# A change to a kernel

A Trainium2 kernel in raw Bass. Each change is traced through the code before it is run; then its result is given, and at the end why.

## The inputs

From the reference program:

~~~python
D_MODEL = 1024
BATCH = 1
SEQ = 256
DEPTH = 1
ROPE_THETA = 10000.0
NORM_EPS = 1e-6
Q_BLOCK = 128
MLA_HEADS = 8
MLA_NOPE_DIM = 64
MLA_ROPE_DIM = 32
MLA_QK_DIM = MLA_NOPE_DIM + MLA_ROPE_DIM
MLA_V_DIM = 64
MLA_Q_LORA = 768
MLA_KV_LORA = 256
MLA_WIDTH = MLA_HEADS * MLA_V_DIM
DIFF_HEADS = 4
DIFF_HEAD_DIM = 64
DIFF_V_DIM = 2 * DIFF_HEAD_DIM
DIFF_WIDTH = DIFF_HEADS * DIFF_V_DIM
N_BRANCHES = 2
IN_WIDTH = MLA_Q_LORA + MLA_KV_LORA + MLA_ROPE_DIM + 3 * DIFF_WIDTH + N_BRANCHES * D_MODEL
N_EXPERTS = 32
TOP_K = 4
D_EXPERT = D_MODEL
SWIGLU_ALPHA = 1.702
SWIGLU_LIMIT = 7.0
kernel_name = 'hybrid_mla_diffattn_gated_moe'
~~~

The reference program's inputs, by name, type and shape:

~~~text
x: float32 [1, 256, 1024]
attn_norm: float32 [1, 1024]
w_in: float32 [1, 1024, 4640]
mla_q_lat_norm: float32 [1, 768]
mla_kv_lat_norm: float32 [1, 256]
mla_w_uq: float32 [1, 768, 768]
mla_w_ukv: float32 [1, 256, 1024]
mla_q_norm: float32 [1, 96]
mla_k_norm: float32 [1, 96]
diff_q_norm: float32 [1, 64]
diff_k_norm: float32 [1, 64]
diff_lambda_q1: float32 [1, 64]
diff_lambda_k1: float32 [1, 64]
diff_lambda_q2: float32 [1, 64]
diff_lambda_k2: float32 [1, 64]
diff_subln: float32 [1, 128]
w_branch_mla: float32 [1, 512, 1024]
w_branch_diff: float32 [1, 512, 1024]
w_out: float32 [1, 1024, 1024]
ffn_norm: float32 [1, 1024]
w_router: float32 [1, 1024, 32]
b_router: float32 [1, 32]
w_mlp1: float32 [1, 32, 1024, 2048]
b_mlp1: float32 [1, 32, 2048]
w_mlp2: float32 [1, 32, 1024, 1024]
b_mlp2: float32 [1, 32, 1024]
~~~

## The kernel

This version passes the check below. Parts that the changes do not touch are left out, as marked.

~~~python
import math
from contextlib import ExitStack
import numpy as np
import concourse.bass as bass
from concourse import mybir
F32 = mybir.dt.float32
F32R = mybir.dt.float32r
I32 = mybir.dt.int32
ALU = mybir.AluOpType
ACT = mybir.ActivationFunctionType
AX = mybir.AxisListType
P = 128
SEQ, D = 256, 1024
NM = SEQ // P
KD = D // P
EPS = 1e-6
HA, NOPE, ROPE_A, VA = 8, 64, 32, 64
QK_A = NOPE + ROPE_A
Q_LORA, KV_LORA = 768, 256
KQ, KKV = Q_LORA // P, KV_LORA // P
HD, DD = 4, 64
SUB, DV = 2 * HD, 2 * DD
WA, WD = HA * VA, HD * DV
LAMBDA_INIT = 0.8 - 0.6 * math.exp(-0.3 * 0)
E, TOP_K, F = 32, 4, D
# ... lines 26 to 28 left out
PAIRS = E // 2
# ... lines 30 to 33 left out
O_DK, O_DV, O_GATE = O_DQ + WD, O_DQ + 2 * WD, O_DQ + 3 * WD
KVW = KV_LORA + ROPE_A
HALF = 512
# ... lines 37 to 46 stand in the diff
QKA_ORDER = (0, 4, 1, 5, 2, 6, 3, 7)
SENTINEL = 3e38
# ... lines 49 to 62 left out
HEAD = head_chunks()
NHEAD = len(HEAD)
SPLIT = [n for n, c in enumerate(HEAD) if c[0] not in ("w_uq", "w_ukv")]
# ... lines 66 to 88 stand in the diff
            return ctx.enter_context(nc.sbuf_tensor(name, [parts, cols], dt))
        sems = {}
        def sem(name):
            if name not in sems:
                sems[name] = ctx.enter_context(nc.semaphore(name))
            return sems[name]
# ... lines 95 to 97 left out
        ring = sb("ring", RING * SLOT)
        feat_r = sb("feat_r", KD * SEQ)
# ... lines 100 to 132 stand in the diff
        onehot = qkT_r[:, hot_0:hot_0 + NM * P].rearrange("p (m e s) -> p m e s", m=NM, e=2)
        gated = qkT_r[:, hot_0 + NM * P:hot_0 + 2 * NM * P].rearrange("p (m e s) -> p m e s", m=NM, e=2)
# ... lines 135 to 145 left out
        ident, before, ones = sb("ident", P), sb("before", P), sb("ones", P)
        mask = sb("mask", 3 * P)
        iota = sb("iota", SLOTS)
        eye32 = sb("eye32", COLS, parts=E)
# ... lines 150 to 155 stand in the diff
        lam = sb("lam", 8)
        logit = sb("logit", NM * (E + 8))
        logit_v = v3(logit[:], NM)
# ... lines 159 to 164 left out
        weightT = sb("weightT", SEQ, parts=E)
        fullest = sb("fullest", 2)
        fullest_i = sb("fullest_i", 1, I32)
# ... lines 168 to 187 stand in the diff
        def gain(ap, n):
            return ap.rearrange("(a n) -> a n", a=1).broadcast_to([P, n])
        tab_v = tab.rearrange("p (m c) -> p m c", m=NM)
        def norm_rotate(eng, name, qk, m, n, width, r, gains, rot, tab0, tmp):
# ... lines 192 to 198 left out
            tt = eng.tensor_tensor
            tt(t4, t4, r.unsqueeze(2).broadcast_to([P, 2 * n, width]), ALU.mult).then_inc(sem(f"{name}_normed"), 1)
            eng.wait_ge(sem(f"{name}_normed"), m + 1)
            for i in range(2):
                g = gains[:, i * width:(i + 1) * width].unsqueeze(1).broadcast_to([P, n, width])
                tt(t4[:, i * n:(i + 1) * n], t4[:, i * n:(i + 1) * n], g, ALU.mult).then_inc(sem(f"{name}_scaled"), 1)
            eng.wait_ge(sem(f"{name}_scaled"), 2 * m + 2)
            for dst, x_, by in ((a, x1, cos), (b, x2, sin), (c, x2, cos), (d, x1, sin)):
                tt(dst, x_, by, ALU.mult).then_inc(sem(f"{name}_rotated"), 1)
            eng.wait_ge(sem(f"{name}_rotated"), 4 * m + 4)
            tt(x1, a, b, ALU.subtract).then_inc(sem(f"{name}_ready"), 1)
            tt(x2, c, d, ALU.add).then_inc(sem(f"{name}_ready"), 1)
# ... lines 211 to 219 stand in the diff
                if n == 6:
                    sp.dma_start(rows_sb[:], rows).then_inc(sem("small_landed"), 16)
# ... lines 222 to 259 stand in the diff
                m, c = i % 2, slice((i // 2) * HALF, (i // 2 + 1) * HALF)
                sp.wait_ge(sem("acc_added"), 4 * (PAIRS - 1) + i + 1)
# ... lines 262 to 267 stand in the diff
                            for i in range(2):
                                load_pair(i, 2 * j + i, r * (PAIRS // 2) + j)
                        sp.wait_ge(sem("rounds_added"), r)
                        for m in range(NM):
                            sp.dma_start(out[m * P:(m + 1) * P, :], acc[:, m]).then_inc(sem("stored"), 16)
                        sp.wait_ge(sem("stored"), 16 * 2 * NM + 16 * NM * r)
                        sp.sem_inc(sem("rounds_stored"), 1)
        @block.gpsimd
        def _(pool):
            pool.memset(ident[:], 0.0).then_inc(sem("const_set"), 1)
            pool.memset(before[:], 1.0).then_inc(sem("const_set"), 1)
            pool.memset(ones[:], 1.0).then_inc(sem("const_set"), 1)
            pool.memset(mask[:], 0.0).then_inc(sem("const_set"), 1)
            pool.memset(eye32[:], 0.0).then_inc(sem("const_set"), 1)
            pool.memset(eps[:], EPS).then_inc(sem("const_set"), 1)
            pool.memset(weight[:], 0.0).then_inc(sem("const_set"), 1)
            pool.memset(fold[:], 0.0).then_inc(sem("const_set"), 1)
            pool.wait_ge(sem("const_set"), 8)
# ... lines 286 to 305 left out
            for m in range(NM):
                r = rstd[:, 40 + HD * m:40 + HD * (m + 1)].unsqueeze(2).broadcast_to([P, HD, DV])
                pool.tensor_tensor(o_b[:, m], o_b[:, m], r, ALU.mult).then_inc(sem("ob_normed"), 1)
# ... lines 309 to 313 left out
        @block.tensor
        def _(pe):
# ... lines 316 to 328 stand in the diff
                        for left, right in ((0, hi), (0, lo), (1, hi)):
                            mm = pe.matmul(banks[m][:, 0:cols], featT[left][:, first + k, m * P:(m + 1) * P], right[:, k - k0, :],
                                           start=(k == 0 and left == 0 and right is hi),
                                           stop=(k == kmax - 1 and left == 1), skip_group_check=True)
                if ks[-1] == k0 + nk - 1 and ms[-1] == NM - 1:
                    mm.then_inc(ring_used, 1)
            def split_product(banks, chunks):
# ... lines 336 to 347 stand in the diff
                return bank[2 * (u % 4)], bank[2 * (u % 4) + 1]
# ... lines 349 to 358 stand in the diff
            for m in range(NM):
                b = unit(4 + m)
                pe.wait_ge(sem("lat_ready"), 2 * (m + 1))
                for k in range(KQ + KKV):
                    src = qlat[:, m, k * P:(k + 1) * P] if k < KQ else kvlat[:, m, (k - KQ) * P:(k - KQ + 1) * P]
# ... lines 364 to 396 left out
            def scores(s):
# ... lines 398 to 400 left out
                for m in range(NM):
                    if s < SUB:
                        lo = DD * (s % 2)
# ... lines 404 to 431 left out
                  .then_inc(sem("valued"), 1)
# ... lines 433 to 444 left out
                mm.then_inc(sem("o_turned"), 1)
# ... lines 446 to 480 left out
            probs_turn(HEADS - 1)
            o_b_turn(1)
# ... lines 483 to 489 stand in the diff
                for i in range(HD):
                    mm = turn(bank[2 + m][:, i * P:(i + 1) * P],
# ... lines 492 to 498 stand in the diff
                    for i in range(4):
                        k = 4 * h + i
                        mm = turn(bank[4 + 2 * h + m][:, i * P:(i + 1) * P], src[:, m, k * P:(k + 1) * P])
                    mm.then_inc(done, 1)
            split_product((bank[0], bank[1]), (chunk_index("w_ba", 0, 0),))
            split_part((bank[2], bank[3]), chunk_index("w_ba", 0, HALF), range(HD), (0,))
# ... lines 505 to 515 stand in the diff
                pe.wait_ge(sem("pick_ready"), j + 1)
# ... lines 517 to 561 left out
            def pair_arrive(i, cycle, c):
                if isinstance(cycle, int):
                    n = NHEAD + (2 * cycle + i) * JOB_CHUNKS + c
                    pe.wait_ge(landed[slot_of(n)], 16 * lap_of(n))
                else:
                    n = NHEAD + CYCLE + i * JOB_CHUNKS + c
                    pe.wait_ge(landed[slot_of(n)], 16 * (CYCLE // WIDE) * cycle + 16 * (lap_of(n) - CYCLE // WIDE))
                return slot(n)
# ... lines 570 to 573 left out
            def scatter(h, j, second):
                pe.wait_ge(sem(f"y_copied{h}"), j + 1)
                for m in range(NM):
                    if second:
                        pe.matmul(bank[2 * h + m][:], weightT[:, m * P:(m + 1) * P], b2_sb[:, h * HALF:(h + 1) * HALF],
# ... lines 579 to 587 stand in the diff
                    pe.wait_ge(sem("acc_added"), 4 * j - 2)
                    start_u(0, j)
                for f in range(2):
# ... lines 591 to 593 left out
                        start_u(1, j)
# ... lines 595 to 622 stand in the diff
                        for m in range(NM):
                            mm = turn(bank[2][:, m * P:(m + 1) * P], gated[:, m].rearrange("p e s -> p (e s)"))
                        mm.then_inc(sem("gated_turned"), 1)
                        if first:
                            weights_turn()
# ... lines 628 to 640 stand in the diff
                if first:
# ... lines 642 to 648 left out
            last = PAIRS // 2 - 1
            with pe.Fori(1, last) as j:
# ... lines 651 to 657 stand in the diff
                    with pe.If(most > r * SLOTS):
                        with pe.Fori(0, PAIRS // 2) as j:
                            pair(0, r * (PAIRS // 2) + j, ahead=False)
# ... lines 661 to 696 stand in the diff
                for m in range(NM):
# ... lines 698 to 709 left out
            act.activation(ssq[:, 4:6], ssq[:, 4:6], ACT.Sqrt, bias=eps[:], scale=1.0 / Q_LORA).then_inc(sem("lat_rooted"), 1)
            act.activation(ssq[:, 6:8], ssq[:, 6:8], ACT.Sqrt, bias=eps[:], scale=1.0 / KV_LORA).then_inc(sem("lat_rooted"), 1)
            split_hi(9)
            act.wait_ge(ring_used, chunk_index("w_in", 4, O_DQ) + 1)
# ... lines 714 to 760 left out
            for m in range(NM):
                act.activation(rstd[:, 16 * m + 8:16 * m + 24], ssq[:, 16 * m + 8:16 * m + 24], ACT.Sqrt, bias=eps[:],
                               scale=1.0 / QK_A).then_inc(sem("qka_rooted"), 1)
# ... lines 764 to 767 left out
                act.wait_ge(sem("o_turned"), i + 1)
                act.wait_ge(ring_used, chunk_index("w_bd", 0, 0))
                k = 4 * (i // 2)
                act.copy(featT[0][:, k:k + 4, (i % 2) * P:(i % 2 + 1) * P], v3(bank[i][:], 4)).then_inc(sem("featT_hi"), 1)
# ... lines 772 to 782 left out
                    act.wait_ge(sem("valued"), s - 1)
                act.copy(probsT[:, s % 2], bank[2 + s % 2][:, 0:3 * P]).then_inc(sem("probsT_copied"), 1)
            def gates_copy(s):
                if s % 4 == 3:
                    g = s // 4
                    act.wait_ge(ring_used, chunk_index("w_in", 4, O_GATE + g * HALF) + 1)
                    for m in range(NM):
                        act.activation(gates[:, m, g * HALF:(g + 1) * HALF], bank[6 + m][:], ACT.Copy,
                                       scale=rstd[:, m:m + 1]).then_inc(sem("gates_copied"), 1)
            act.wait_ge(sem("lat_ready"), 4)
            for lo, hi in ((0, SUB), (SUB, SUB + HA)):
# ... lines 794 to 798 left out
                for s in range(lo, hi + 1):
# ... lines 800 to 818 left out
                    if s == SUB + 3:
                        act.wait_ge(sem("ob_summed"), NM)
                        act.activation(ssq[:, 40:40 + 2 * HD], ssq[:, 40:40 + 2 * HD], ACT.Sqrt, bias=eps[:],
                                       scale=1.0 / DV).then_inc(sem("ob_rooted"), 1)
            act.wait_ge(sem("scores"), SUB + HA)
            act.dma_start(b1_sb, b1).then_inc(sem("bias_landed"), 16)
            act.dma_start(b2_sb, b2).then_inc(sem("bias_landed"), 16)
            act.wait_ge(sem("valued"), SUB + HA)
            act.dma_start(g_ffn, gain(ffn_norm, D)).then_inc(sem("ffn_gain_landed"), 16)
# ... lines 828 to 836 left out
            for i in range(4):
                h, m = i // 2, i % 2
                act.wait_ge(sem("merged_turned"), i + 1)
# ... lines 840 to 847 stand in the diff
                h, m = i // 2, i % 2
                act.wait_ge(sem("t_turned"), i + 1)
                act.copy(tT[:, 4 * h:4 * h + 4, m * P:(m + 1) * P], v3(bank[4 + i][:], 4)).then_inc(sem("tT_copied"), 1)
# ... lines 851 to 863 left out
            act.activation(ssq[:, 54:56], ssq[:, 54:56], ACT.Sqrt, bias=eps[:], scale=1.0 / D).then_inc(sem("h_rooted"), 1)
# ... lines 865 to 873 left out
                    act.copy(xT[:, 4 * i:4 * i + 4, :], v3(bank[b0 + i][:], 4)).then_inc(sem("xT_copied"), 1)
# ... lines 875 to 878 left out
            def pair(j, first=False, ahead=True, again=False):
                if again:
                    xT_copy(j, 6)
                for f in range(2):
                    act.wait_ge(sem(f"glu_ready{f}"), j + 1)
                    act.activation(sig[:, f], glu[:, f], ACT.Sigmoid, scale=ALPHA).then_inc(sem(f"sig_ready{f}"), 1)
                    act.wait_ge(sem(f"act_turned{f}"), j + 1)
                    act.wait_ge(ring_used, JOB_CHUNKS * j + NHEAD)
                    act.copy(aT[f], v3(bank[6 + f][:], 4)).then_inc(sem(f"aT_copied{f}"), 1)
                act.wait_ge(sem("gated_turned"), j + 1)
                if not first:
                    act.wait_ge(sem("scattered"), 4 * j)
                else:
                    act.wait_ge(sem("weights_turned"), 1)
                act.copy(gatedT, bank[2][:, 0:SEQ]).then_inc(sem("gatedT_copied"), 1)
                if first:
# ... lines 895 to 901 stand in the diff
                pair(j)
            pair(PAIRS - 1, ahead=False)
# ... lines 904 to 911 left out
        def _(dve):
            chain = [0]
            def link(ins):
                chain[0] += 1
                ins.then_inc(sem("dve_chain"), 1)
# ... lines 917 to 943 stand in the diff
                    dve.reciprocal(rstd[:, 0:NM], ssq[:, 0:NM]).then_inc(sem("x_inverted"), 1)
                split_lo(i)
            dve.wait_ge(sem("small_landed"), 16)
            link(tt(scratch_m[:, 0:2 * DD], lam_in[:, 0:2 * DD], lam_in[:, 2 * DD:], ALU.mult))
            dve.tensor_reduce(lam[:, 0:2], v3(scratch_m[:, 0:2 * DD], 2), AX.X, ALU.add).then_inc(sem("lambda_summed"), 1)
# ... lines 949 to 951 left out
            for m in range(NM):
                stt(qlat[:, m], qlat[:, m], rstd[:, 4 + m:5 + m], g_qlat, ALU.mult, ALU.mult).then_inc(sem("lat_ready"), 1)
# ... lines 954 to 972 left out
            def scale_mask(s):
# ... lines 974 to 976 left out
                scale = DD ** -0.5 if s < SUB else QK_A ** -0.5
# ... lines 978 to 986 left out
                dve.wait_ge(sem("valued"), s + 1)
# ... lines 988 to 1029 left out
            for s in range(SUB, SUB + HA + 1):
                if s < SUB + HA:
                    scale_mask(s)
                if s >= SUB + 1:
# ... lines 1034 to 1040 stand in the diff
            def gate(name, h, g0, b0):
                dve.wait_ge(ring_used, chunk_index(name, 0, h * HALF) + 1)
                for m in range(NM):
# ... lines 1044 to 1050 stand in the diff
            gate("w_bd", 1, D, 4)
            split_lo(24)
            for h in range(2):
                gate("w_ba", h, 0, 2 * h)
                dve.wait_ge(sem("branch_gated"), 6 + 2 * h)
                for m in range(NM):
                    c = slice(h * HALF, (h + 1) * HALF)
                    tt(merged[:, m, c], gates[:, m, c], gates[:, m, D + c.start:D + c.stop], ALU.add)\
                        .then_inc(sem("merged_ready"), 1)
# ... lines 1060 to 1066 stand in the diff
            dve.wait_ge(sem("merged_turned"), 4)
            for h in range(2):
                dve.wait_ge(ring_used, chunk_index("w_out", 4, h * HALF) + 1)
                c = slice(h * HALF, (h + 1) * HALF)
                for m in range(NM):
                    tt(acc[:, m, c], bank[2 * h + m][:], acc[:, m, c], ALU.add).then_inc(sem("h_ready"), 1)
                for m in range(NM):
                    dve.wait_ge(sem("h_ready"), 2 * h + m + 1)
                    tt(t_sb[:, m, c], acc[:, m, c], g_ffn[:, c], ALU.mult).then_inc(sem("hg_ready"), 1)
            dve.wait_ge(sem("h_squared"), 4)
            tt(ssq[:, 54:56], ssq[:, 50:52], ssq[:, 52:54], ALU.add).then_inc(sem("h_summed"), 1)
            dve.wait_ge(sem("partials"), 1)
            dve.tensor_copy(partial[:], bank[0][:, 0:SEQ]).then_inc(sem("partial_copied"), 1)
# ... lines 1080 to 1082 left out
            dve.wait_ge(sem("scores"), SUB + HA)
# ... lines 1084 to 1112 left out
            for m in range(NM):
                dve.wait_ge(sem("placed"), m + 1)
                ins = tt(onehot[:, m], iota_b, spread(place_v[:, m, 0:2]), ALU.is_equal)
            ins.then_inc(sem("onehot_ready"), 1)
            for m in range(NM):
# ... lines 1118 to 1121 left out
                ts(weight_v[:, m, 0:E], expd_v[:, m], grec[:, m:m + 1], None, ALU.mult).then_inc(sem("weights_ready"), 1)
            def onehots(j):
                for m in range(NM):
                    ins = tt(onehot[:, m], iota_b, spread(place_v[:, m, bass.ds(2 * j, 2)]), ALU.is_equal)
# ... lines 1126 to 1128 left out
            def pair(j, first=False):
                dve.wait_ge(sem("onehot_ready"), j + 1)
                if first:
                    dve.wait_ge(sem("weights_ready"), NM)
                else:
                    dve.wait_ge(sem("gated_turned"), j)
                for m in range(NM):
                    ins = tt(gated[:, m], onehot[:, m], spread(weight_v[:, m, bass.ds(2 * j, 2)]), ALU.mult)
                ins.then_inc(sem("gated_ready"), 1)
                dve.wait_ge(sem("gathered"), 2 * j + 2)
# ... lines 1139 to 1145 stand in the diff
                    ts(lin[:, f], bank[2 * f + 1][:], LIMIT, -LIMIT, ALU.min, ALU.max).then_inc(sem(f"lin_ready{f}"), 1)
                    dve.wait_ge(sem(f"glu_ready{f}"), j + 1)
                    dve.wait_ge(sem(f"lin_ready{f}"), 2 * j + 1)
                    stt(lin[:, f], lin[:, f], 1.0, glu[:, f], ALU.add, ALU.mult).then_inc(sem(f"lin_ready{f}"), 1)
                    dve.wait_ge(sem(f"lin_ready{f}"), 2 * j + 2)
                    dve.wait_ge(sem(f"sig_ready{f}"), j + 1)
                    tt(act_out[:, f], lin[:, f], sig[:, f], ALU.mult).then_inc(sem(f"act_ready{f}"), 1)
                picks(j + 1).then_inc(sem("pick_ready"), 1)
                if first:
                    dve.wait_ge(sem("counts"), 1)
                    link(dve.tensor_reduce(fullest[:, 0:1], bank[3][:, 0:E], AX.X, ALU.max))
                    dve.tensor_copy(fullest_i[:], fullest[:, 0:1]).then_inc(sem("counted"), 1)
                for h in range(2):
                    if h == 1:
                        dve.wait_ge(ring_used, JOB_CHUNKS * j + NHEAD + JOB_CHUNKS)
                        dve.tensor_copy(y_sb[:, HALF:], bank[5][:]).then_inc(sem("y_copied1"), 1)
                    for m in range(NM):
                        dve.wait_ge(sem("scattered"), 4 * j + 2 * h + m + 1)
                        a = acc[:, m, h * HALF:(h + 1) * HALF]
                        tt(a, bank[2 * h + m][:], a, ALU.add).then_inc(sem("acc_added"), 1)
# ... lines 1166 to 1178 left out
            with dve.If(most > SLOTS):
                with dve.Fori(1, ROUNDS) as r:
                    with dve.If(most > r * SLOTS):
# ... lines 1182 to 1186 left out
                        dve.sem_inc(sem("rounds_added"), 1)
TABLES = 5
ROW_PARTS = (NM * (ROPE_A + DD), 2 * DD, 2 * QK_A, 4 * DD, DV, E, KD * E)
def rope_tables():
    cols = []
# ... lines 1192 to 1197 left out
def head_weights(by_name):
    parts = []
    for name, k0, nk, c0, cols in HEAD:
        block = by_name[name][k0 * P:(k0 + nk) * P, c0:c0 + cols]
        parts.append(block.reshape(nk, P, cols).transpose(1, 0, 2).reshape(-1))
# ... lines 1203 to 1209 stand in the diff
                           a["diff_lambda_q2"], a["diff_lambda_k1"], a["diff_lambda_k2"], a["diff_subln"], a["b_router"]])
    w_rt = a["w_router"].reshape(KD, P, E).transpose(1, 0, 2).reshape(P, KD * E)
    return np.ascontiguousarray(np.concatenate([rope_tables(), np.broadcast_to(rows, (P, rows.size)), w_rt], axis=1))
def kernel(**inputs):
    import concourse.bacc as _bacc
# ... lines 1215 to 1221 stand in the diff
    laid["rows"] = row_params(a)
    arrays = {f"in_{name}": value for name, value in laid.items()}
# ... lines 1224 to 1228 left out
~~~

## The check

Each version is built for the chip and then run in the instruction-level simulator with its race detector on. The run must end, and the outputs must be finite and agree with the reference within bounds. A version can fail by a data race, a semaphore race, a deadlock, NaN or inf, wrong values, a read of memory that it has not written, or a refusal by the build. The simulator fills memory that was never written with NaN and refuses most reads of bytes that still belong to an earlier tile.

## Change 1, to the kernel above

~~~diff
--- before.py
+++ after.py
@@ -37,10 +37,14 @@
 RING, SLOT = 12, 2048
 HEAD_RING = 8
 BUFFERS = RING - 1 - HEAD_RING
-EXTRA = 4
-WIDE = RING + EXTRA
-ONCE = (12, 2, 4, 7)
-JOB_CHUNKS = 3 * KD
+DOUBLE = 2 * SLOT
+EXTRA = 2
+WIDE = RING // 2 + EXTRA
+ONCE = (3, 6)
+PIECES = 4
+WARM = 28
+FIRST = None
+JOB_CHUNKS = 3 * KD // 2
 CYCLE = 2 * JOB_CHUNKS
 assert CYCLE % WIDE == 0
 BIG = 1e30
@@ -66,23 +70,15 @@
 def ring_place(n):
     return n - NHEAD - sum(c < n - NHEAD for c in ONCE)
 def slot_of(n):
-    if n < NHEAD:
-        return n % HEAD_RING
     if n - NHEAD in ONCE:
         return WIDE + ONCE.index(n - NHEAD)
-    s = ring_place(n) % WIDE
-    if s < EXTRA:
-        return RING + s
-    return (NHEAD + s - EXTRA) % HEAD_RING if s < EXTRA + HEAD_RING else s - EXTRA
+    return ring_place(n) % WIDE
 def lap_of(n):
-    s = slot_of(n)
-    if s >= WIDE:
-        return 1
-    return sum(slot_of(i) == s for i in range(min(n + 1, NHEAD))) + (0 if n < NHEAD else ring_place(n) // WIDE + 1)
+    return 1 if n - NHEAD in ONCE else ring_place(n) // WIDE + 1
 HEAD_AT = [P * sum(nk * cols for _, _, nk, _, cols in HEAD[:n]) for n in range(NHEAD)]
 def chunk_index(matrix, k, c0):
     return next(n for n, (w, k0, nk, c, _) in enumerate(HEAD) if (w, c) == (matrix, c0) and k0 <= k < k0 + nk)
-def build(nc, x, attn_norm, q_lat_norm, kv_lat_norm, ffn_norm, b1, b2, head_w, expert_w, rows, out):
+def build(nc, x, x_turned, g_turned, q_lat_norm, kv_lat_norm, ffn_norm, b1, b2, head_w, expert_w, rows, out):
     ctx = ExitStack()
     with ctx:
         def sb(name, cols, dt=F32, parts=P):
@@ -100,33 +96,33 @@
         acc_r = sb("acc_r", NM * D)
         tok_r = sb("tok_r", NM * D)
         gate_r = sb("gate_r", NM * 2 * D)
-        lat_r = sb("lat_r", NM * (Q_LORA + KVW))
-        qkd_r = sb("qkd_r", NM * 2 * WD)
-        qka_r = sb("qka_r", NM * 2 * HA * QK_A)
-        v_r = sb("v_r", NM * (WD + WA))
-        latT_r = sb("latT_r", (KQ + KKV) * SEQ)
+        pool_r = sb("pool_r", 2 * SLOT + NM * (2 * HA * QK_A + Q_LORA + KVW))
+        latT_r, v_r = pool_r[:, 0:SLOT], pool_r[:, SLOT:2 * SLOT]
+        lat_0 = 2 * SLOT + NM * 2 * HA * QK_A
+        qka_r, lat_r = pool_r[:, 2 * SLOT:lat_0], pool_r[:, lat_0:]
         qkT_r = sb("qkT_r", 2 * HA * SEQ)
-        soft_r = sb("soft_r", 6 * 384)
+        late_r = sb("late_r", NM * 2 * WD + 6 * 384)
+        qkd_r, soft_r = late_r[:, 0:NM * 2 * WD], late_r[:, NM * 2 * WD:]
         v3 = lambda t, a: t.rearrange("p (a b) -> p a b", a=a)
         acc = v3(acc_r[:], NM)
-        xn = v3(tok_r[:], NM)
+        xn, xT_raw = v3(tok_r[:], NM), v3(tok_r[:], KD)
         featT = v3(feat_s[:], KD), v3(ring_s[:, (RING - 1) * SLOT:RING * SLOT], KD)
         gates = v3(gate_r[:], NM)
-        g_attn, g_qlat, g_kvlat = gate_r[:, 0:D], gate_r[:, D:D + Q_LORA], gate_r[:, D + Q_LORA:D + Q_LORA + KV_LORA]
+        g_qlat, g_kvlat = gate_r[:, D:D + Q_LORA], gate_r[:, D + Q_LORA:D + Q_LORA + KV_LORA]
         qlat, kvlat = v3(lat_r[:, 0:NM * Q_LORA], NM), v3(lat_r[:, NM * Q_LORA:], NM)
         o_a = lat_r[:, 0:NM * WA].rearrange("p (m h d) -> p m h d", m=NM, h=HA)
-        qkd = qkd_r[:].rearrange("p (m h d) -> p m h d", m=NM, h=2 * SUB)
-        qka = qka_r[:].rearrange("p (m h d) -> p m h d", m=NM, h=2 * HA)
+        qkd = qkd_r.rearrange("p (m h d) -> p m h d", m=NM, h=2 * SUB)
+        qka = qka_r.rearrange("p (m h d) -> p m h d", m=NM, h=2 * HA)
         dv, va = v3(v_r[:, 0:NM * WD], NM), v_r[:, NM * WD:].rearrange("p (m h d) -> p m h d", m=NM, h=HA)
-        latT = v3(latT_r[:], KQ + KKV)
-        o_raw = latT_r[:].rearrange("p (m h d) -> p m h d", m=NM, h=SUB)
+        latT = v3(latT_r, KQ + KKV)
+        o_raw = latT_r.rearrange("p (m h d) -> p m h d", m=NM, h=SUB)
         dqkT = v3(tok_r[:], SUB)
         qkaT = v3(qkT_r[:], 2 * HA)
         squares = qkT_r[:, 0:2 * HA * QK_A]
         o_b = qkd_r[:, 0:NM * WD].rearrange("p (m h d) -> p m h d", m=NM, h=HD)
         g_ffn = soft_r[:, 0:D]
         merged, t_sb, tT = xn, xn, v3(feat_r[:], KD)
-        soft = v3(soft_r[:], 6)
+        soft = v3(soft_r, 6)
         scored, probs, probsT = soft[:, 0:2], soft[:, 2:4], soft[:, 4:6]
         b1_sb, b2_sb = qkT_r[0:E, 0:2 * F], qkT_r[0:E, 2 * F:2 * F + D]
         hot_0 = 3 * D
@@ -150,6 +146,7 @@
         place, weight = sb("place", NM * COLS), sb("weight", NM * COLS)
         place_v, weight_v = v3(place[:], NM), v3(weight[:], NM)
         eps = sb("eps", 1)
+        g_col = sb("g_col", KD)
         ssq = sb("ssq", 64)
         rstd = sb("rstd", 64)
         nmax, sums, rsum = (sb(n, 2 * (SUB + HA)) for n in ("nmax", "sums", "rsum"))
@@ -168,20 +165,26 @@
         scratch_m = sb("scratch_m", 4 * DD)
         bank = [ctx.enter_context(nc.psum_tensor(f"bank{i}", [P, HALF], F32)) for i in range(8)]
         landed = [sem(f"landed{s}") for s in range(WIDE + len(ONCE))]
+        head_landed = [sem(f"head_landed{s}") for s in range(HEAD_RING)]
         ring_used = sem("ring_used")
-        extra = [latT_r[:], qka_r[:, 0:SLOT], v_r[:], lat_r[:, 0:SLOT]]
-        extra += [qkd_r[:], soft_r[:, 0:SLOT], gate_r[:, 0:SLOT], gate_r[:, SLOT:]]
-        def slot(n, cols=SLOT):
+        extra = [pool_r[:, 0:DOUBLE], pool_r[:, DOUBLE:2 * DOUBLE]]
+        once = [gate_r[:], late_r[:, 0:DOUBLE]]
+        def head_slot(n, cols=SLOT):
+            s = n % HEAD_RING
+            return ring[:, s * SLOT:s * SLOT + cols]
+        def slot(n):
             s = slot_of(n)
-            return ring[:, s * SLOT:s * SLOT + cols] if s < RING else extra[s - RING]
+            if s < EXTRA:
+                return extra[s]
+            return ring[:, (s - EXTRA) * DOUBLE:(s - EXTRA + 1) * DOUBLE] if s < WIDE else once[s - WIDE]
         def head_view(n):
             _, _, nk, _, cols = HEAD[n]
-            return v3(slot(n, nk * cols), nk)
+            return v3(head_slot(n, nk * cols), nk)
         def split_views(i):
             n = SPLIT[i]
             _, _, nk, _, cols = HEAD[n]
             hi = (HEAD_RING + i % BUFFERS) * SLOT
-            lo = slot_of(n) * SLOT
+            lo = (n % HEAD_RING) * SLOT
             return ring_s[:, hi:hi + nk * cols], ring_s[:, lo:lo + nk * cols]
         def load_expert_chunk(eng, n, c, pair):
             eng.dma_start(slot(n), expert_w[pair, c]).then_inc(landed[slot_of(n)], 16)
@@ -211,9 +214,13 @@
         block = ctx.enter_context(nc.Block())
         @block.sync
         def _(sp):
-            sp.dma_start(acc[:, 0], x[0:P, :]).then_inc(sem("x_landed0"), 16)
-            sp.dma_start(acc[:, 1], x[P:2 * P, :]).then_inc(sem("x_landed1"), 16)
+            HALF_K = KD // 2 * SEQ
             for n, (_, _, nk, _, cols) in enumerate(HEAD):
+                if n < 2:
+                    c = slice(n * HALF_K, (n + 1) * HALF_K)
+                    sp.dma_start(tok_r[:, c], x_turned[:, c]).then_inc(sem(f"xT_landed{n}"), 16)
+                elif n < 2 + NM:
+                    sp.dma_start(acc[:, n - 2], x[(n - 2) * P:(n - 1) * P, :]).then_inc(sem(f"x_landed{n - 2}"), 16)
                 if n == 4:
                     sp.dma_start(g_qlat, gain(q_lat_norm, Q_LORA)).then_inc(sem("lat_gain_landed"), 16)
                     sp.dma_start(g_kvlat, gain(kv_lat_norm, KV_LORA)).then_inc(sem("lat_gain_landed"), 16)
@@ -222,38 +229,43 @@
                 if n >= HEAD_RING:
                     sp.wait_ge(ring_used, n - HEAD_RING + 1)
                 src = head_w[HEAD_AT[n]:HEAD_AT[n] + P * nk * cols].rearrange("(p n) -> p n", p=P)
-                sp.dma_start(slot(n, nk * cols), src).then_inc(landed[slot_of(n)], 16)
-            def load_pair(i, pair, cycle):
-                for c in range(JOB_CHUNKS):
+                sp.dma_start(head_slot(n, nk * cols), src).then_inc(head_landed[n % HEAD_RING], 16)
+            def load_pair(i, pair, cycle, chunks=JOB_CHUNKS):
+                for c in range(chunks):
                     n = NHEAD + i * JOB_CHUNKS + c
-                    if n - NHEAD in ONCE[1:] and isinstance(cycle, int):
+                    if n - NHEAD in ONCE and cycle is FIRST:
                         continue
                     place = ring_place(n)
-                    if not isinstance(cycle, int):
+                    if cycle is not FIRST:
                         sp.wait_ge(ring_used, CYCLE * cycle + n - WIDE + 1)
                         n += CYCLE
                     elif place >= WIDE:
                         last = next(i for i in range(NHEAD, n)
                                     if i - NHEAD not in ONCE and ring_place(i) == place - WIDE)
                         sp.wait_ge(ring_used, last + 1)
-                    elif n - NHEAD == ONCE[0]:
-                        sp.wait_ge(sem("o_turned"), NM)
-                    elif place >= EXTRA:
-                        sp.wait_ge(ring_used, min(NHEAD + place - EXTRA - HEAD_RING + 1, NHEAD))
                     elif place == 0:
                         sp.wait_ge(sem("ob_diffed"), NM)
+                        sp.wait_ge(sem("valued"), SUB + HA)
                     elif place == 1:
                         sp.wait_ge(sem("qka_turned"), HA)
-                    elif place == 2:
-                        sp.wait_ge(sem("valued"), SUB + HA)
+                        sp.wait_ge(sem("o_turned"), 4)
                     else:
-                        sp.wait_ge(sem("o_turned"), 4)
+                        sp.wait_ge(ring_used, min(NHEAD - HEAD_RING + 2 * (place - EXTRA + 1), NHEAD))
                     load_expert_chunk(sp, n, c, pair)
             for i in range(2):
-                load_pair(i, i, 0)
-            with sp.Fori(1, PAIRS // 2) as j:
+                load_pair(i, i, FIRST)
+            last = PAIRS // 2 - 1
+            with sp.Fori(1, last) as j:
                 for i in range(2):
                     load_pair(i, 2 * j + i, j)
+            load_pair(0, 2 * last, last)
+            load_pair(1, 2 * last + 1, last, 8)
+            for q in range(PIECES):
+                n = NHEAD + CYCLE * last + JOB_CHUNKS + 8 + q // 2
+                if q % 2 == 0:
+                    sp.wait_ge(ring_used, n - WIDE + 1)
+                c = slice((q % 2) * SLOT, (q % 2 + 1) * SLOT)
+                sp.dma_start(slot(n)[:, c], expert_w[PAIRS - 1, 8 + q // 2, :, c]).then_inc(sem(f"piece_landed{q}"), 16)
             sp.wait_ge(sem("counted"), 1)
             most = sp.value_load(fullest_i[0:1, 0:1], min_val=0, max_val=SEQ)
             for i in range(2 * NM):
@@ -262,6 +274,8 @@
                 sp.dma_start(out[m * P:(m + 1) * P, c], acc[:, m, c]).then_inc(sem("stored"), 16)
             sp.wait_ge(sem("stored"), 16 * 2 * NM)
             with sp.If(most > SLOTS):
+                for q in range(0, PIECES, 2):
+                    sp.sem_inc(landed[slot_of(NHEAD + CYCLE * last + JOB_CHUNKS + 8 + q // 2)], 16)
                 with sp.Fori(1, ROUNDS) as r:
                     with sp.If(most > r * SLOTS):
                         with sp.Fori(0, PAIRS // 2) as j:
@@ -316,13 +330,13 @@
             def turn(dst, src, rows=P):
                 return pe.transpose(dst, src, ident[0:rows, 0:rows])
             def arrive(n):
-                pe.wait_ge(landed[slot_of(n)], 16 * lap_of(n))
+                pe.wait_ge(head_landed[n % HEAD_RING], 16 * (n // HEAD_RING + 1))
             def split_part(banks, n, ks, ms=range(NM)):
                 name, k0, nk, _, cols = HEAD[n]
                 i = SPLIT.index(n)
                 first = 4 if name == "w_ba" else 0
                 kmax = KD if name in ("w_in", "w_out") else 4
-                pe.wait_ge(sem("lo_ready"), 2 * i + (2 if ks[-1] == k0 + nk - 1 else 1))
+                pe.wait_ge(sem("lo_ready"), 2 * i + (2 if ks[-1] >= k0 + nk // 2 else 1))
                 hi, lo = (v3(v, nk) for v in split_views(i))
                 for m in ms:
                     for k in ks:
@@ -336,12 +350,8 @@
                 for n in chunks:
                     split_part(banks, n, range(HEAD[n][1], HEAD[n][1] + HEAD[n][2]))
             pe.wait_ge(sem("ident_ready"), 1)
-            for m in range(NM):
-                pe.wait_ge(sem("xg_ready"), m + 1)
-                for k in range(KD):
-                    mm = turn(bank[2 * m + k // 4][:, (k % 4) * P:(k % 4 + 1) * P], xn[:, m, k * P:(k + 1) * P])
-                    if k % 4 == 3:
-                        mm.then_inc(sem("xgT_turned"), 1)
+            for i in range(WARM):
+                turn(bank[7][:, 0:P], ident[:])
             def unit(u):
                 if u >= 4:
                     pe.wait_ge(sem("unit_copied"), 2 * (u - 3))
@@ -349,10 +359,9 @@
             def project(u, c0):
                 i = chunk_index("w_in", 0, c0)
                 split_product(unit(u), (i, i + 1))
-            for m in range(NM):
-                pe.wait_ge(sem("featT_ready"), 2 * (m + 1))
-                split_part(unit(0), 0, range(KD // 2), (m,))
-            split_part(unit(0), 1, range(KD // 2, KD))
+            for k in range(KD):
+                pe.wait_ge(sem("x_lo"), k + 1)
+                split_part(unit(0), 2 * k // KD, (k,))
             project(1, O_Q + Q_LORA // 2)
             project(2, O_KV)
             project(3, O_DQ)
@@ -483,7 +492,7 @@
             values(HEADS - 1)
             pe.wait_ge(sem("gates_copied"), 8)
             for m in range(NM):
-                pe.wait_ge(sem("featT_ready"), 5 + m)
+                pe.wait_ge(sem("featT_ready"), 1 + m)
                 split_part((bank[6], bank[7]), chunk_index("w_bd", 0, 0), range(HD), (m,))
             pe.wait_ge(sem("headed"), HEADS)
             for m in range(NM):
@@ -492,7 +501,7 @@
                               o_a[:, m, 2 * i:2 * i + 2, :].rearrange("p a b -> p (a b)"))
                 mm.then_inc(sem("o_turned"), 1)
             split_product((bank[4], bank[5]), (chunk_index("w_bd", 0, HALF),))
-            pe.wait_ge(sem("featT_ready"), 8)
+            pe.wait_ge(sem("featT_ready"), 4)
             def turn_half(src, h, done, ready):
                 for m in range(NM):
                     pe.wait_ge(ready, 2 * h + m + 1)
@@ -505,11 +514,11 @@
             turn_half(merged, 0, sem("merged_turned"), sem("merged_ready"))
             split_part((bank[2], bank[3]), chunk_index("w_ba", 0, HALF), range(HD), (1,))
             n = chunk_index("w_out", 0, 0)
-            pe.wait_ge(sem("featT_ready"), 10)
+            pe.wait_ge(sem("featT_ready"), 6)
             split_part((bank[0], bank[1]), n, range(KD // 2), (0,))
             turn_half(merged, 1, sem("merged_turned"), sem("merged_ready"))
             split_part((bank[0], bank[1]), n, range(KD // 2), (1,))
-            pe.wait_ge(sem("featT_ready"), 12)
+            pe.wait_ge(sem("featT_ready"), 8)
             split_product((bank[0], bank[1]), (n + 1,))
             split_product((bank[2], bank[3]), (n + 2, n + 3))
             def start_u(f, j):
@@ -579,9 +588,9 @@
                                   start=True, stop=False, skip_group_check=True)
                     pe.matmul(bank[2 * h + m][:], gatedT[:, m * P:(m + 1) * P], y_sb[:, h * HALF:(h + 1) * HALF],
                               start=not second, stop=True, skip_group_check=True).then_inc(sem("scattered"), 1)
-            def pair(i, cycle, first=False, second=False, ahead=True):
+            def pair(i, cycle, first=False, second=False, ahead=True, end=False):
                 j = 2 * cycle + i
-                if not ahead and not isinstance(cycle, int):
+                if not ahead and not end:
                     pe.wait_ge(sem("onehot_ready"), j + 1)
                     pe.wait_ge(sem("aT_copied1"), j)
                     gather(6)
@@ -595,28 +604,47 @@
                     for k in range(KD):
                         if f == 0 and k % 4 == 0:
                             pe.wait_ge(sem("xT_copied"), 2 * j + k // 4 + 1)
-                        w = pair_arrive(i, cycle, f * KD + k).rearrange("p (e g n) -> p e g n", e=2, g=2)
+                        if k % 2 == 0:
+                            two = pair_arrive(i, cycle, (f * KD + k) // 2)
+                        w = two.rearrange("p (k e g n) -> p k e g n", k=2, e=2, g=2)[:, k % 2]
                         for g, b in enumerate((bank[2 * f], bank[2 * f + 1])):
                             for e in range(2):
                                 mm = pe.matmul(b[e * SLOTS:(e + 1) * SLOTS, :], xT[:, k, e * SLOTS:(e + 1) * SLOTS],
                                                w[:, e, g, :], start=False, stop=(k == KD - 1), skip_group_check=True)
-                        mm.then_inc(ring_used, 1)
+                        if k % 2:
+                            mm.then_inc(ring_used, 1)
                         if f == 1 and k == 5:
                             pe.wait_ge(sem("act_ready0"), j + 1)
                             turn_act(0)
-                for c in range(KD):
-                    h = c // 4
-                    if h == 0 and c % 2 == 0:
-                        pe.wait_ge(sem(f"aT_copied{c // 2}"), j + 1)
-                    w = pair_arrive(i, cycle, 2 * KD + c).rearrange("p (q e n) -> p q e n", q=2, e=2)
-                    for q in range(2):
-                        k = 2 * (c % 4) + q
+                for c in range(4):
+                    h = c // 2
+                    if h == 0:
+                        pe.wait_ge(sem(f"aT_copied{c}"), j + 1)
+                    if not (end and h):
+                        four = pair_arrive(i, cycle, 8 + c)
+                    else:
+                        four = slot(NHEAD + (2 * cycle + i) * JOB_CHUNKS + 8 + c)
+                    w = four.rearrange("p (k e n) -> p k e n", k=4, e=2)
+                    for q in range(4):
+                        k = 4 * (c % 2) + q
+                        if end and h and q % 2 == 0:
+                            pe.wait_ge(sem(f"piece_landed{2 * (c - 2) + q // 2}"), 16)
                         for e in range(2):
                             mm = pe.matmul(bank[4 + h][e * SLOTS:(e + 1) * SLOTS, :],
                                            aT[k // 4][:, k % 4, e * SLOTS:(e + 1) * SLOTS], w[:, q, e, :],
                                            start=(k == 0), stop=(k == KD - 1), skip_group_check=True)
-                    mm.then_inc(ring_used, 1)
-                    if c == 1:
+                        if c == 2 and q == (1 if end else 3):
+                            if q == 3:
+                                mm.then_inc(ring_used, 1)
+                            pe.wait_ge(sem("gatedT_copied"), j + 1)
+                            if ahead:
+                                pe.wait_ge(sem("xT_copied"), 2 * j + 4)
+                            if first:
+                                pe.wait_ge(sem("weightT_copied"), 1)
+                            scatter(0, j, second)
+                    if c != 2 or end:
+                        mm.then_inc(ring_used, 1)
+                    if c == 0:
                         pe.wait_ge(sem("act_ready1"), j + 1)
                         turn_act(1)
                         pe.wait_ge(sem("gated_ready"), j + 1)
@@ -628,13 +656,6 @@
                         if ahead:
                             pe.wait_ge(sem("onehot_ready"), j + 2)
                             gather(0)
-                    if c == 5:
-                        pe.wait_ge(sem("gatedT_copied"), j + 1)
-                        if ahead:
-                            pe.wait_ge(sem("xT_copied"), 2 * j + 4)
-                        if first:
-                            pe.wait_ge(sem("weightT_copied"), 1)
-                        scatter(0, j, second)
                 if ahead:
                     pe.wait_ge(sem("acc_added"), 4 * j + 2)
                     start_u(0, j + 1)
@@ -651,7 +672,7 @@
                 pair(0, j)
                 pair(1, j)
             pair(0, last)
-            pair(1, last, ahead=False)
+            pair(1, last, ahead=False, end=True)
             most = pe.value_load(fullest_i[0:1, 0:1], min_val=0, max_val=SEQ)
             with pe.If(most > SLOTS):
                 with pe.Fori(1, ROUNDS) as r:
@@ -661,36 +682,45 @@
                             pair(1, r * (PAIRS // 2) + j, ahead=False)
         @block.scalar
         def _(act):
-            act.dma_start(g_attn, gain(attn_norm, D)).then_inc(sem("gain_landed"), 16)
-            act.wait_ge(sem("const_set"), 8)
+            act.dma_start(g_col[:], g_turned).then_inc(sem("gain_landed"), 16)
+            def x_hi(k):
+                act.activation(featT[0][:, k], xT_raw[:, k], ACT.Copy, scale=g_col[:, k:k + 1]).then_inc(sem("x_hi"), 1)
             def x_square(m):
                 act.wait_ge(sem(f"x_landed{m}"), 16)
                 act.activation(qkd_r[:, m * D:(m + 1) * D], acc[:, m], ACT.Square, accum_out=ssq[:, m:m + 1])\
                    .then_inc(sem("x_squared"), 1)
-            x_square(0)
-            def split_hi(i):
+            def split_hi(i, halves=1):
                 n = SPLIT[i]
-                act.wait_ge(landed[slot_of(n)], 16 * lap_of(n))
+                act.wait_ge(head_landed[n % HEAD_RING], 16 * (n // HEAD_RING + 1))
                 if i >= BUFFERS:
                     act.wait_ge(ring_used, SPLIT[i - BUFFERS] + 1)
                 _, _, nk, _, cols = HEAD[n]
-                act.copy(split_views(i)[0], slot(n, nk * cols)).then_inc(sem("hi_ready"), 1)
-            for i in range(4):
-                act.wait_ge(sem("xgT_turned"), i + 1)
-                act.copy(featT[0][:, 4 * (i % 2):4 * (i % 2) + 4, (i // 2) * P:(i // 2 + 1) * P], v3(bank[i][:], 4))\
-                   .then_inc(sem("featT_hi"), 1)
-                if i == 1:
-                    split_hi(0)
+                for a in range(halves):
+                    c = slice(a * nk * cols // halves, (a + 1) * nk * cols // halves)
+                    ins = act.copy(split_views(i)[0][:, c], head_slot(n, nk * cols)[:, c])
+                    if a == halves - 1:
+                        ins.then_inc(sem("hi_ready"), 1)
+                    else:
+                        ins.then_inc(sem("first_hi"), 1)
+            act.wait_ge(sem("gain_landed"), 16)
+            act.wait_ge(sem("xT_landed0"), 16)
+            for k in range(KD // 2):
+                x_hi(k)
+            split_hi(0, 2)
+            act.wait_ge(sem("xT_landed1"), 16)
+            for k in range(KD // 2, KD):
+                x_hi(k)
             split_hi(1)
+            x_square(0)
             x_square(1)
             split_hi(2)
+            act.wait_ge(sem("const_set"), 8)
             act.wait_ge(sem("x_squared"), NM)
             act.activation(ssq[:, 0:NM], ssq[:, 0:NM], ACT.Sqrt, bias=eps[:], scale=1.0 / D).then_inc(sem("x_rooted"), 1)
             act.wait_ge(sem("x_inverted"), 1)
             def project_copy(u, m, dst, n):
                 act.activation(dst, bank[2 * (u % 4) + m][:, 0:n], ACT.Copy, scale=rstd[:, m:m + 1])\
                    .then_inc(sem("unit_copied"), 1)
-            act.wait_ge(sem("xgT_turned"), 4)
             for u, c0 in enumerate((O_Q, O_Q + Q_LORA // 2, O_KV)):
                 split_hi(2 * u + 3)
                 act.wait_ge(ring_used, chunk_index("w_in", 4, c0) + 1)
@@ -840,8 +870,7 @@
                 act.copy(featT[0][:, 4 * h:4 * h + 4, m * P:(m + 1) * P], v3(bank[4 + i][:], 4))\
                    .then_inc(sem("featT_hi"), 1)
             act.wait_ge(sem("merged_ready"), 2 * NM)
-            for c in ONCE[2:]:
-                load_expert_chunk(act, NHEAD + c, c, 0)
+            load_expert_chunk(act, NHEAD + ONCE[0], ONCE[0], 0)
             split_hi(26)
             split_hi(27)
             def tT_copy(i):
@@ -895,7 +924,7 @@
                     act.copy(weightT[:], bank[2][0:E, SEQ:]).then_inc(sem("weightT_copied"), 1)
                 if ahead:
                     xT_copy(j + 1, 0)
-                act.wait_ge(ring_used, JOB_CHUNKS * j + NHEAD + 2 * KD + KD // 2)
+                act.wait_ge(ring_used, JOB_CHUNKS * j + NHEAD + 10)
                 act.copy(y_sb[:, 0:HALF], bank[4][:]).then_inc(sem("y_copied0"), 1)
             pair(0, first=True)
             with act.Fori(1, PAIRS - 1) as j:
@@ -917,27 +946,32 @@
                 dve.wait_ge(sem("dve_chain"), chain[0])
             tt, ts, stt = dve.tensor_tensor, dve.tensor_scalar, dve.scalar_tensor_tensor
             dve.memset(logit_v[:, :, E:], -SENTINEL).then_inc(sem("sentinels"), 1)
-            dve.wait_ge(sem("gain_landed"), 16)
-            for m in range(NM):
-                dve.wait_ge(sem(f"x_landed{m}"), 16)
-                tt(xn[:, m], acc[:, m], g_attn, ALU.mult).then_inc(sem("xg_ready"), 1)
             def split_lo(i, halves=(0, 1)):
                 n = SPLIT[i]
                 _, _, nk, _, cols = HEAD[n]
                 hi, lo = split_views(i)
-                dve.wait_ge(sem("hi_ready"), i + 1)
+                if i == 0 and halves == (0,):
+                    dve.wait_ge(sem("first_hi"), 1)
+                else:
+                    dve.wait_ge(sem("hi_ready"), i + 1)
                 for a in halves:
                     c = slice(a * nk * cols // 2, (a + 1) * nk * cols // 2)
-                    tt(lo[:, c], slot(n, nk * cols)[:, c], hi[:, c], ALU.subtract).then_inc(sem("lo_ready"), 1)
+                    tt(lo[:, c], head_slot(n, nk * cols)[:, c], hi[:, c], ALU.subtract).then_inc(sem("lo_ready"), 1)
             def turned_lo(i, k, m, b, before):
                 dve.wait_ge(sem("featT_hi"), before + i + 1)
                 c = slice(m * P, (m + 1) * P)
                 tt(featT[1][:, k:k + 4, c], v3(bank[b][:], 4), featT[0][:, k:k + 4, c], ALU.subtract)\
                     .then_inc(sem("featT_ready"), 1)
-            for i in range(4):
-                turned_lo(i, 4 * (i % 2), i // 2, i, 0)
-                if i == 1:
-                    split_lo(0)
+            def x_lo(k):
+                dve.wait_ge(sem("x_hi"), k + 1)
+                stt(featT[1][:, k], xT_raw[:, k], g_col[:, k:k + 1], featT[0][:, k], ALU.mult, ALU.subtract)\
+                    .then_inc(sem("x_lo"), 1)
+            for k in range(KD // 2):
+                x_lo(k)
+            split_lo(0, (0,))
+            split_lo(0, (1,))
+            for k in range(KD // 2, KD):
+                x_lo(k)
             for i in range(1, 9):
                 if i == 3:
                     dve.wait_ge(sem("x_rooted"), 1)
@@ -1034,7 +1068,7 @@
                     split_lo(14 + (s - 1) // 2, ((s - 1) % 2,))
                     if s == SUB + HA:
                         for m in range(NM):
-                            turned_lo(m, 0, m, m, 4)
+                            turned_lo(m, 0, m, m, 0)
                     head_out(s - 1)
                 diff_piece(s)
             split_lo(22)
@@ -1044,7 +1078,7 @@
                     g = gates[:, m, g0 + h * HALF:g0 + (h + 1) * HALF]
                     tt(g, bank[b0 + m][:], g, ALU.mult).then_inc(sem("branch_gated"), 1)
             for m in range(NM):
-                turned_lo(2 + m, 4, m, 2 + m, 4)
+                turned_lo(2 + m, 4, m, 2 + m, 0)
             dve.wait_ge(sem("gates_ready"), NM)
             gate("w_bd", 0, D, 6)
             split_lo(23)
@@ -1060,7 +1094,7 @@
                 if h == 1:
                     split_lo(25)
                 for m in range(NM):
-                    turned_lo(2 * h + m, 4 * h, m, 4 + 2 * h + m, 8)
+                    turned_lo(2 * h + m, 4 * h, m, 4 + 2 * h + m, 4)
             split_lo(26)
             split_lo(27)
             dve.wait_ge(sem("ffn_gain_landed"), 16)
@@ -1139,7 +1173,7 @@
                 dve.wait_ge(sem("gated_ready"), j + 1)
                 onehots(j + 1).then_inc(sem("onehot_ready"), 1)
                 for f in range(2):
-                    dve.wait_ge(ring_used, JOB_CHUNKS * j + NHEAD + KD * (f + 1))
+                    dve.wait_ge(ring_used, JOB_CHUNKS * j + NHEAD + KD // 2 * (f + 1))
                     if not first:
                         dve.wait_ge(sem(f"act_turned{f}"), j)
                     ts(glu[:, f], bank[2 * f][:], LIMIT, None, ALU.min).then_inc(sem(f"glu_ready{f}"), 1)
@@ -1203,7 +1237,8 @@
     return np.concatenate(parts)
 def expert_weights(w1, w2):
     up = w1.reshape(PAIRS, 2, KD, P, 2, 2, HALF).transpose(0, 5, 2, 3, 1, 4, 6).reshape(PAIRS, 2 * KD, P, SLOT)
-    down = w2.reshape(PAIRS, 2, KD // 2, 2, P, 2, HALF).transpose(0, 5, 2, 4, 3, 1, 6).reshape(PAIRS, KD, P, SLOT)
+    down = w2.reshape(PAIRS, 2, 2, 4, P, 2, HALF).transpose(0, 5, 2, 4, 3, 1, 6).reshape(PAIRS, 4, P, DOUBLE)
+    up = up.reshape(PAIRS, KD, 2, P, SLOT).transpose(0, 1, 3, 2, 4).reshape(PAIRS, KD, P, DOUBLE)
     return np.concatenate([up, down], axis=1)
 def row_params(a):
     rows = np.concatenate([a["diff_q_norm"], a["diff_k_norm"], a["mla_q_norm"], a["mla_k_norm"], a["diff_lambda_q1"],
@@ -1215,7 +1250,10 @@
     from concourse.bass_utils import run_bass_kernel_spmd as _run
     nc = _bacc.Bacc("TRN2", target_bir_lowering=False, num_devices=1, dynamic_dma_scratch_size=1024)
     a = {name: np.ascontiguousarray(value)[0] for name, value in inputs.items()}
-    laid = {name: a[name] for name in ("x", "attn_norm", "mla_q_lat_norm", "mla_kv_lat_norm", "ffn_norm", "b_mlp1", "b_mlp2")}
+    laid = {"x": a["x"],
+            "x_turned": np.ascontiguousarray(a["x"].reshape(SEQ, KD, P).transpose(2, 1, 0)).reshape(P, KD * SEQ),
+            "g_turned": np.ascontiguousarray(a["attn_norm"].reshape(KD, P).T)}
+    laid |= {name: a[name] for name in ("mla_q_lat_norm", "mla_kv_lat_norm", "ffn_norm", "b_mlp1", "b_mlp2")}
     laid["head_w"] = head_weights({"w_in": a["w_in"], "w_uq": a["mla_w_uq"], "w_ukv": a["mla_w_ukv"],
                                    "w_bd": a["w_branch_diff"], "w_ba": a["w_branch_mla"], "w_out": a["w_out"]})
     laid["expert_w"] = expert_weights(a["w_mlp1"], a["w_mlp2"])
~~~

### Trace

1. The hunks, in order.
   - Constants: double-width slots (DOUBLE = 4096 columns), WIDE = 8, ONCE = (3, 6), PIECES = 4, JOB_CHUNKS = 12, CYCLE = 24.
   - Slot functions, and semaphores split into `head_landed` and `landed`.
   - Buffers: `pool_r` joins latT, v, qka and lat; `late_r` joins qkd and soft; `g_col` is new.
   - sync: `x_turned` loads, new first-lap waits, and a last pair loaded partly by `piece_landed0..3`.
   - tensor: warm-up turns in bank 7, the first product k by k, the expert pair with two or four k per chunk, and an `end` variant.
   - scalar and vector: `x_hi`, `x_lo`, `first_hi`, and new `ring_used` and `featT_hi` counts.
   - Host: new layouts of the weights and of x.

2. Is the head start ordered? ACT waits `gain_landed` and `xT_landed0`/`xT_landed1` before `x_hi`. DVE waits `x_hi` k+1 before its `stt`, and PE waits `x_lo` k+1. The host's `transpose(2, 1, 0)` gives [P, 8, 256], which matches `xT_raw`; `g_turned` is [128, 8]. The chain from DMA to ACT to DVE to PE covers every new name.

3. Could `split_lo(0, (0,))` run before its hi half? `split_hi(0, 2)` raises `first_hi` after columns 0 to 1/2 and `hi_ready` after the rest; DVE waits on the matching one. PE for k=0,1 needs `lo_ready` 1, and for k=2,3 it needs 2. For chunk 1 (k0 = 4), k=4,5 need 3 and k=6,7 need 4. `ring_used` rises at k=3 and k=7, so two chunks give two increments.

4. Do removed waits expose anything? ACT's `const_set` wait moved, but it still precedes the Sqrt that reads `eps`. DVE no longer waits for `x_landed`, but it later waits `x_rooted`, which ACT raises after both `x_square` calls. The warm turns write bank 7 ahead of unit 3, on the same engine, and matmuls complete in program order by the Trainium skill's TensorE page. The `featT_ready` counts 1+m, 4, 6, 8 are each four below the old ones, and `turned_lo`'s `before` values drop by four with them.

5. Space: `pool_r` is 4096 + 2·(1536 + 1056) = 9280 columns, the sum of the four old buffers; `late_r` is 4352 = 2048 + 2304. Only `g_col` adds bytes, 32 per partition.

6. First-lap slots. Indices 0, 1, 2, 4, 5, 7, 8, 9 take places 0 to 7. Place 0 covers latT and v, and waits `ob_diffed` and `valued`. Place 1 covers qka and lat columns 0–1023, and waits `qka_turned` and `o_turned` 4. Place 2 covers head slots 0 and 1 and waits `NHEAD - 8 + 2`, which is right if NHEAD is a multiple of 8; `head_chunks` is left out. Chunk 3 goes to `gate_r` after `merged_ready` 4, DVE's last read of the gates. The load of chunk 6 stands in lines left out, as do the aliases of lines 135 to 145; nothing is concluded from them.

7. Steady laps. For a later cycle, sync waits `CYCLE * cycle + n - WIDE + 1`, the chunk eight before. Does PE's count agree? The loop waits 16·3·cycle + 16·(lap − 3). For cycle 1, index 2: place 24, lap 4, giving 64 on slot 0; that slot held places 0, 8 and 16 before, so four loads make 64. A pair raises `ring_used` eight times in the up phase (odd k) and four times in the down phase: c=0, 1, 3 after the loop, and c=2 at q=3 before `scatter`. That is 12 = JOB_CHUNKS. DVE's thresholds 4 and 8 and ACT's 10 fall at the ends of the two up halves and of bank 4's group at c=1.

8. The down order: c=0 uses `aT[0]`, then `turn_act(1)` is issued, then c=1 waits `aT_copied1`. `scatter(0)` at c=2 waits `gatedT_copied`, `xT_copied` when `ahead`, and `y_copied0`, which needs only count 10. No cycle arises here.

9. The last pair on sync, with last = 7: `load_pair(1, 2 * last + 1, last, 8)` runs `for c in range(chunks)`, so it loads c = 0..7, the eight up chunks. The pieces then go to `n = NHEAD + CYCLE * last + JOB_CHUNKS + 8 + q // 2`. For q=0,1 that is chunk 8, for q=2,3 chunk 9, from `expert_w[PAIRS - 1, 8 + q // 2, :, c]`. They raise `piece_landed0..3`, not `landed`. Chunks 10 and 11 of pair 15 are loaded by no printed line before the If.

10. The same pair on PE is `pair(1, last, ahead=False, end=True)`. For c=0, h=0, `if not (end and h)` is true, so `pair_arrive(1, 7, 8)` runs. Its n is NHEAD + 15·12 + 8 = NHEAD + 188; place 186, slot 2, lap 24. The wait is `landed[2]` ≥ 384.

11. Who raises `landed[2]` to 384? Slot 2 takes places 2, 10, ..., 178, which are 23 loads, so 368. The 24th should be place 186, but that chunk arrives as pieces on `piece_landed0` and `piece_landed1`. Is another increment on the way? `sp.sem_inc(landed[slot_of(... + 8 + q // 2)], 16)` would raise it, but it stands inside `sp.If(most > SLOTS)`, after `sp.wait_ge(sem("stored"), 16 * 2 * NM)`. The output stores before it wait `acc_added` at 4·15 + 1 and more.

12. `acc_added` 61 needs DVE to add pair 15's scattered banks, and `scatter(0)` is issued by PE at c=2, behind the c=0 wait. PE therefore waits for sync, and sync waits through DVE for PE. ACT also stops, at `ring_used` 12·15 + NHEAD + 10. The cycle holds on every schedule and for any routing, since the If comes after the blocked point.

13. Had that wait passed, c=2,3 would have read chunks 10 and 11, at places 188 and 189 (slots 4 and 5), which hold chunks 2 and 3 of the same pair. The wait comes first, so this is not reached.

14. Weighing: the head path, the slot laps and the `ring_used` counts close on the printed lines, with a small residue in unseen aliases. The last pair's down chunks 8 and 9 are delivered under `piece_landed`, while PE waits for chunk 8 under `landed[2]` at 384, which stays at 368. This is certain on every schedule. The forecast is that the run stops with PE, DVE, ACT and sync waiting on each other in pair 15.

Verdict before the run: it deadlocks (chance of passing: 2 in 100).

### Result

The version deadlocked.

~~~text
DeadlockException: Deadlock detected!
simulate(): machine quiescent with 41 timeline(s) still parked — deadlock:
  core 0 I-2884: parked on SemWait { wait: SyncWait { sync_type: semaphore, id: 102, ant_name: Some("landed2"), wait_mode: sem_ge_imm, wait_value: Some(384), wait_reg: None }, receive_overhead_ns: 29 }
  core 0 I-3767: parked on SemWait { wait: SyncWait { sync_type: semaphore, id: 189, ant_name: Some("act_turned1"), wait_mode: sem_ge_imm, wait_value: Some(16), wait_reg: None }, receive_overhead_ns: 4 }
  core 0 I-423: parked on SemWait { wait: SyncWait { sync_type: semaphore, id: 134, ant_name: Some("acc_added"), wait_mode: sem_ge_imm, wait_value: Some(61), wait_reg: None }, receive_overhead_ns: 0 }
[cut]
~~~

## Trying a fix

Steps 9 to 12 found this fault: `landed2` stays at 368 against 384, and `acc_added` 61 cannot follow. The `act_turned1` 16 wait sits behind the same `c == 0` wait. Sync must load chunks 8 and 9 whole, and 10 and 11 as pieces, including the branch's compensating increments.

~~~diff
--- before.py
+++ after.py
@@ -260,11 +260,11 @@
                     load_pair(i, 2 * j + i, j)
             load_pair(0, 2 * last, last)
-            load_pair(1, 2 * last + 1, last, 8)
+            load_pair(1, 2 * last + 1, last, 10)
             for q in range(PIECES):
-                n = NHEAD + CYCLE * last + JOB_CHUNKS + 8 + q // 2
+                n = NHEAD + CYCLE * last + JOB_CHUNKS + 10 + q // 2
                 if q % 2 == 0:
                     sp.wait_ge(ring_used, n - WIDE + 1)
                 c = slice((q % 2) * SLOT, (q % 2 + 1) * SLOT)
-                sp.dma_start(slot(n)[:, c], expert_w[PAIRS - 1, 8 + q // 2, :, c]).then_inc(sem(f"piece_landed{q}"), 16)
+                sp.dma_start(slot(n)[:, c], expert_w[PAIRS - 1, 10 + q // 2, :, c]).then_inc(sem(f"piece_landed{q}"), 16)
             sp.wait_ge(sem("counted"), 1)
             most = sp.value_load(fullest_i[0:1, 0:1], min_val=0, max_val=SEQ)
@@ -276,5 +276,5 @@
             with sp.If(most > SLOTS):
                 for q in range(0, PIECES, 2):
-                    sp.sem_inc(landed[slot_of(NHEAD + CYCLE * last + JOB_CHUNKS + 8 + q // 2)], 16)
+                    sp.sem_inc(landed[slot_of(NHEAD + CYCLE * last + JOB_CHUNKS + 10 + q // 2)], 16)
                 with sp.Fori(1, ROUNDS) as r:
                     with sp.If(most > r * SLOTS):
~~~

Places 186 and 187 then raise `landed` of slots 2 and 3 to 384, and the pieces fill slots 4 and 5 in the halves that PE waits for by `piece_landed0` to `piece_landed3`. Sync's piece waits, `ring_used` NHEAD + 183 and NHEAD + 184, fall inside pair 15's first up chunks, so no new cycle arises. No space is added. What remains is a race or wrong value hidden behind the deadlock, such as in the left-out load of chunk 6; this weighs little. Chance of passing: 88 in 100.

The patched version passed the check.

The run confirms that sync and PE now agree on chunks 8 to 11 of pair 15, without a race or wrong values; the patched version was not run on a chip. The patch cures the fault and gives up nothing: the last two chunks still arrive in halves. No run tested the `sem_inc` hunk alone, and the output does not show whether its branch was taken.

## Why change 1 failed

The deciding rule, from the code, is that a wait needs its full count, and an increment issued behind a point that depends on that wait cannot supply it. Before the change one loop, `sp.Fori(1, PAIRS // 2)`, loaded all `JOB_CHUNKS` chunks of each later pair under `landed`, the same semaphores that PE's `pair_arrive` waited on. By that arithmetic a chip would hang too; the Trainium skill's page on hangs lists unsatisfiable semaphore waits as a cause (not run).

The trace in hindsight. Steps 9 to 12 decided it, and their counts recompute.

Step 12 is false in one detail: "ACT also stops, at `ring_used` 12·15 + NHEAD + 10". Before that line, `pair` on ACT waits `act_turned1` at j + 1 = 16, which PE has not raised, and the message shows that wait parked.

The second fault, in steps 9 and 13 (chunks 10 and 11 unloaded, slots 4 and 5 holding chunks 2 and 3), is real by the code; the patched version loads both as pieces. Step 13 skips one wait: had the wait for chunk 8 passed, PE would have stopped at chunk 9 (place 187, slot 3, lap 24) on `landed3` 384 against 368, so chunks 10 and 11 would still not have been read.

Step 6 left the load of chunk 6, NHEAD and the aliases to omitted lines; the patched version, with the same lines there, settles those doubts for the simulator only.

To carry over. When a special last trip moves some chunks to other semaphores, list for each chunk index which semaphore the loader raises and which the consumer waits on, and recount the old semaphore to its last wait.
